# A change to a kernel

A Trainium2 kernel in raw Bass. Each change is traced through the code before it is run; then its result is given, and at the end why.

## The inputs

From the reference program:

~~~python
D_MODEL = 1024
BATCH = 1
SEQ = 128
DEPTH = 1
DEC_BATCH = 1
DEC_SEQ = 1024
PAST_LEN = 128
GRID_W = 64
N_HEADS = 16
HEAD_DIM = 64
D_RWKV = N_HEADS * HEAD_DIM
D_CONV = D_MODEL
CONV_W = 3
D_DECAY_LORA = 64
D_AAA_LORA = 64
D_GATE_LORA = 128
D_FF = 4 * D_MODEL
N_BRANCH = 2
D_IN_PROJ = 3 * D_RWKV + 2 * D_DECAY_LORA + 2 * D_AAA_LORA + D_GATE_LORA + 3 * D_CONV + N_BRANCH * D_MODEL
EPS = 1e-6
LNX_EPS = 64e-5
kernel_name = 'bidir_rwkv7_shortconv_flow_step'
_drawn_inputs = setup_inputs
def setup_inputs(seed: int = 0) -> dict:
    key = jax.random.key(seed)
    ks = jax.random.split(key, 32)
    def nrm(i, shape, scale):
        return scale * jax.random.normal(ks[i], shape, dtype=jnp.float32)
    st_shape = (DEC_BATCH, DEPTH, N_HEADS, HEAD_DIM, HEAD_DIM)
    return {
        'x_prompt': nrm(0, (BATCH, SEQ, D_MODEL), 1.0),
        'x_sample': nrm(1, (DEC_BATCH, DEC_SEQ, D_MODEL), 1.0),
        'state_rwkv_fwd': nrm(2, st_shape, 0.5),
        'state_rwkv_bwd': nrm(3, st_shape, 0.5),
        'c': nrm(4, (DEC_BATCH, D_MODEL), 1.0),
        'c_ctx': nrm(5, (D_MODEL,), 1.0),
        'norm1_g': 1.0 + nrm(6, (DEPTH, D_MODEL), 0.05),
        'norm2_g': 1.0 + nrm(7, (DEPTH, D_MODEL), 0.05),
        'w_ada': nrm(8, (DEPTH, D_MODEL, 6 * D_MODEL), 0.5 * D_MODEL ** -0.5),
        'b_ada': nrm(9, (DEPTH, 6 * D_MODEL), 0.02),
        'w_in': nrm(10, (DEPTH, D_MODEL, D_IN_PROJ), D_MODEL ** -0.5),
        'w0': -1.0 + nrm(11, (DEPTH, 2, D_RWKV), 0.3),
        'w2': nrm(12, (DEPTH, 2, D_DECAY_LORA, D_RWKV), 0.1),
        'a0': nrm(13, (DEPTH, 2, D_RWKV), 0.1),
        'a2': nrm(14, (DEPTH, 2, D_AAA_LORA, D_RWKV), 0.5 * D_AAA_LORA ** -0.5),
        'g2': nrm(15, (DEPTH, D_GATE_LORA, D_RWKV), D_GATE_LORA ** -0.5),
        'k_k': 0.85 + nrm(16, (DEPTH, D_RWKV), 0.05),
        'k_a': 1.0 + nrm(17, (DEPTH, D_RWKV), 0.05),
        'r_k': nrm(18, (DEPTH, N_HEADS, HEAD_DIM), 0.1),
        'lnx_w': 1.0 + nrm(19, (DEPTH, D_RWKV), 0.05),
        'lnx_b': nrm(20, (DEPTH, D_RWKV), 0.02),
        'conv_w': nrm(21, (DEPTH, CONV_W, D_CONV), CONV_W ** -0.5),
        'w_pa': nrm(22, (DEPTH, D_RWKV, D_MODEL), D_RWKV ** -0.5),
        'w_pb': nrm(23, (DEPTH, D_CONV, D_MODEL), D_CONV ** -0.5),
        'w_o': nrm(24, (DEPTH, D_MODEL, D_MODEL), D_MODEL ** -0.5),
        'w_ff1': nrm(25, (DEPTH, D_MODEL, D_FF), D_MODEL ** -0.5),
        'w_ff2': nrm(26, (DEPTH, D_FF, D_MODEL), D_FF ** -0.5),
        'final_norm_g': 1.0 + nrm(27, (D_MODEL,), 0.05),
    }
def setup_inputs(seed=0):
    import zlib
    import numpy as np
    out = dict(_drawn_inputs(seed))
    spreads = {}
    factors = {'state_rwkv_fwd': 8.0,
     'state_rwkv_bwd': 8.0,
     'k_k': 22.925,
     'lnx_w': 8.0,
     'lnx_b': 42.744,
     'norm2_g': 3.048}
    for name, (base, spread) in spreads.items():
        noise = np.random.default_rng([zlib.crc32(name.encode()), seed]).standard_normal(out[name].shape)
        drawn = base * np.exp(spread * noise) if base else spread * noise
        out[name] = __import__('jax').numpy.asarray(drawn.astype(out[name].dtype))
    for name, factor in factors.items():
        out[name] = (out[name] * factor).astype(out[name].dtype)
    return out
~~~

## The kernel

This version passes the check below. Parts that the changes do not touch are left out, as marked.

~~~python
from contextlib import ExitStack
import concourse.bass as bass
from concourse import mybir
F32 = mybir.dt.float32
BF16 = mybir.dt.bfloat16
F32R = mybir.dt.float32r
ALU = mybir.AluOpType
ACT = mybir.ActivationFunctionType
P = 128
D = 1024
KT = D // P
LAT, CTX = 1024, 128
# ... lines 13 to 15 left out
C = 128
NC_LAT = LAT // C
NC = T // C
PAIRS = 8
HD = 64
# ... lines 21 to 69 left out
        self.at = {x: n for n, x in enumerate(order)}
# ... lines 71 to 89 left out
UNITS = PAIRS * NC
SETS = 5
LOADS = 5
TOKS = 4
FIN_ORDER = [3, 4, 2, 5, 1, 6, 0, 7, 8]
# ... lines 95 to 105 left out
def finals(s):
    p, j = divmod(s, NC)
    if s < 0 or s >= UNITS:
        return []
    if j > 4:
        return [(p, FIN_ORDER[j - 5], NC * p + j - 5)]
    return [(p - 1, FIN_ORDER[4 + j], NC * (p - 1) + 4 + j)] if p else []
TAIL = [(PAIRS - 1, FIN_ORDER[i], NC * (PAIRS - 1) + i) for i in range(4, NC)]
class Chain:
    def __init__(self, eng, sem):
        self.eng, self.sem, self.n = eng, sem, 0
    def step(self, ins):
        ins.then_inc(self.sem, 1)
        self.n += 1
    def settle(self):
        self.eng.wait_ge(self.sem, self.n)
def flow_step(nc, xs, xp, wblocks, pack, packl, vecs, csil_in, consts, gfin, y_out, yp_out, st_out):
    ctx = ExitStack()
    with ctx:
        def sem(name):
            return ctx.enter_context(nc.semaphore(name))
# ... lines 127 to 132 left out
        banks = [gbank[:, 0, :], gbank[:, 1, :]]
        banks += [ctx.enter_context(nc.psum_tensor(f"bank{i}", [P, 512], F32)) for i in range(2, 4)]
        inv = ctx.enter_context(nc.psum_tensor("inv", [P, 2, 512], F32))
        ser = ctx.enter_context(nc.psum_tensor("ser", [P, 2, 512], F32))
        banks += [inv[:, 0, :], inv[:, 1, :], ser[:, 0, :], ser[:, 1, :]]
        def sb(st, name, shape, dt=F32):
            return st.enter_context(nc.sbuf_tensor(name, shape, dt))
        ring = [sb(ctx, f"ring{s}", [P, KT, P]) for s in range(RING)]
        wsp = [[sb(ctx, f"wsp{x}{q}", [P, KT, P], F32R) for x in range(2)] for q in range(2)]
        ident = sb(ctx, "ident", [P, P])
        bones = sb(ctx, "bones", [P, P])
        ones = sb(ctx, "ones", [P, P])
        sel = sb(ctx, "sel", [P, 2])
        mods = sb(ctx, "mods", [P, 48, 2])
        csil = sb(ctx, "csil", [P, KT, 2])
        eps_t = sb(ctx, "eps_t", [P, 2])
        vec = sb(ctx, "vec", [P, 48 + 16])
# ... lines 150 to 186 left out
        sc = ExitStack()
        gmat = [sb(sc, f"gmat{q}", [P, 2, 2, 4, P]) for q in range(SETS)]
        xt = sb(sc, "xt", [P, 4, 2, HD])
        ltc = [sb(sc, f"ltc{q}", [P, 2, HD]) for q in range(3)]
        lm = [[sb(sc, f"lm{q}{lev}", [P, 2, HD]) for lev in range(LEVELS - 1)] for q in range(2)]
        m1t = [sb(sc, f"m1t{q}", [P, 2, HD]) for q in range(2)]
        tc, xtb, p1 = (sb(sc, n, [P, 2, 2, HD]) for n in ("tc", "xtb", "p1"))
        ur = sb(sc, "ur", [P, 2, 2, HD])
        up = sb(sc, "up", [P, 2, 2, HD])
        stg = sb(sc, "stg", [P, 2, HD])
        sfin = sb(sc, "sfin", [P, 2, HD])
        ub = [sb(sc, f"ub{q}", [P, 2, 4, C]) for q in range(LOADS)]
        vb = [sb(sc, f"vb{q}", [P, 2, P]) for q in range(LOADS)]
        tok = [sb(sc, f"tok{q}", [P, 2, 4, HD]) for q in range(TOKS)]
# ... lines 201 to 207 stand in the diff
        pair_x0 = ExitStack()
        pair_st.close()
        x0 = sb(pair_x0, "x0", [P, NC, D])
        pair_x0.close()
        later = ExitStack()
# ... lines 213 to 245 left out
        frs = sb(fin, "frs", [P, NC])
        fin.close()
        names = """mul1_ok x_in held_in cst_in mask_in pro_full pro_act pro_dve xt_out0 xt_out1 cst_ok ss_ok rs_a1 xnrm_ok csil_a csil_ok ada1_full
            mrow1_ok mt1_full xlo_dve xlo_pool wsplit_hi wsplit_lo gl_ok pk_in half_ok fill_full kksq_ok logw_ok lw_ok kf_ok exp_ok op_ok kd_ok prod_ok conv_ok bon_ok
            so_ar00 so_ar01 so_ar10 so_ar11 so_bk00 so_bk01 so_bk10 so_bk11 so_v so_f xb_out ga_out gb_out
# ... lines 251 to 257 stand in the diff
        w_full = [ctx.enter_context(nc.semaphore(f"w_full{s}")) for s in range(RING)]
        bon_in = [ctx.enter_context(nc.semaphore(f"bon_in{s}")) for s in range(5)]
        u_in = [ctx.enter_context(nc.semaphore(f"u_in{s}")) for s in range(LOADS)]
        ev = {e: ctx.enter_context(nc.semaphore(f"emptied_by_{e}")) for e in "AD"}
        MIX_FILLS, WO_FILLS, FF_FILLS = 6 * KT, 3 * KT, 3 * (HB + KT)
# ... lines 263 to 265 left out
        def cols(cg):
            return slice(cg * GN, (cg + 1) * GN)
        def heads(x):
            return x.rearrange("p (h v) -> p h v", h=2)
        def two(x):
            return x.unsqueeze(1).to_broadcast([x.shape[0], 2, x.shape[1]])
        halves_of = [slice(0, HD), slice(HD, P)]
        def at_level(s, i):
            both = [(v, lev) for v, lev in ((s + 2, i), (s + 1, 3 + i)) if 0 <= v < UNITS]
# ... lines 275 to 277 left out
        def sums(n):
            return min(n, 3 * UNITS + 2)
        def place_of(v):
            return 2 * (v % 2) + v // 2 % 2
        def pick(at):
            return slice(at[0], at[-1] + 1, at[-1] - at[0] if len(at) == 2 else 1)
        def streams(both):
            return slice(both[0][0] % 2, both[-1][0] % 2 + 1)
        def xt_of(both):
            return xt[:, pick([place_of(v) for v, lev in both]), :, :]
        def levels_of(both):
            at = [lev for v, lev in both]
# ... lines 290 to 296 left out
        def _(sp):
# ... lines 298 to 303 left out
            sp.dma_start(vec[:], vecs).then_inc(S["cst_in"], 16)
# ... lines 305 to 354 left out
            def unit_in(v):
# ... lines 356 to 360 left out
                if v >= LOADS:
                    sp.wait_ge(S["y_full"], v - LOADS + 1)
                for d in range(2):
                    sp.dma_start(ub[q][:, d, :, :], op_d[p, d, chunk(d, j)]).then_inc(u_in[q], 16)
                    sp.dma_start(vb[q][:, d, :], v_d[p, chunk(d, j)]).then_inc(u_in[q], 16)
            def pl_load(p):
                if p >= 2:
                    sp.wait_ge(S["xa_ok"], NC * (p - 1))
                sp.dma_start(pl[p % 2][:], packl[p]).then_inc(S[f"pl_in{p % 2}"], 16)
            def bonus_in(p, c, n):
                if n >= 5:
                    sp.wait_ge(S["xa_ok"], n - 4)
                sp.dma_start(fbon[:, n % 5, :], bon_d[p, :, c * C:(c + 1) * C]).then_inc(bon_in[n % 5], 16)
# ... lines 374 to 383 left out
            for s in range(UNITS):
# ... lines 385 to 389 left out
                if j == 3:
                    for x in range(4):
                        b = N_MOD0 + 4 * p + x
                        sp.wait_ge(S["ada_full"], 4 * p + x + 1)
                        load(b + RING)
                for q, c, n in finals(s - 1):
                    sp.wait_ge(S["xa_ok"], n + 1)
                    sp.dma_start(xa_d[q, :, c * C:(c + 1) * C], yf[q % 2][:, c * C:(c + 1) * C]).then_inc(S[f"xa_out{q % 2}"], 16)
# ... lines 398 to 408 left out
            for q, c, n in finals(UNITS - 1) + TAIL:
                sp.wait_ge(S["xa_ok"], n + 1)
                sp.dma_start(xa_d[q, :, c * C:(c + 1) * C], yf[q % 2][:, c * C:(c + 1) * C]).then_inc(S[f"xa_out{q % 2}"], 16)
# ... lines 412 to 416 left out
        def _(pool):
# ... lines 418 to 433 left out
            def start_inverse(v, part):
                q, g = v % 3, gmat[v % SETS]
                if part == 0:
                    pool.wait_ge(S["gram_ok"], 2 * v + 2)
# ... lines 438 to 452 left out
            def triangles(v):
                for n, b in enumerate(halves_of):
                    for d in range(2):
                        GT(tt[v % 2][b, d, :, b], xt[b, place_of(v), :, :], two(ttm[b, d, :]), ALU.mult).then_inc(S["tri_ok"], 1)
                    pool.wait_ge(S["tri_ok"], 4 * v + 2 * n + 2)
            def there(v):
                return 0 <= v < UNITS
# ... lines 460 to 477 left out
            pool.wait_ge(S["xa_ok"], UNITS)
# ... lines 479 to 517 left out
        def _(pe):
            def mm(out, lhsT, rhs, start, stop):
                return nc.tensor.matmul(out, lhsT, rhs, start=start, stop=stop)
# ... lines 521 to 584 left out
            def single(p, name, lhsT, rhs):
                for cg in range(G):
                    mm(free_bank(p, name, cg)[:, :GN], lhsT, rhs[:, cols(cg)], True, True).then_inc(S["fill_full"], 1)
# ... lines 588 to 598 left out
            for p in range(PAIRS):
                pe.wait_ge(S["pk_in"], 16 * p + 16)
                for name, cg in LOW_RANK:
                    d = int(name[1])
                    ds = slice(d * HD, (d + 1) * HD)
                    at, src = (PK_W2, wl) if name[0] == "w" else (PK_A2, al)
                    o = free_bank(p, name, cg)
                    mm(o[:, :GN], pk[ds, at + d * P:at + (d + 1) * P], src[ds, cols(cg)], True, True).then_inc(S["fill_full"], 1)
                for name in AFTER:
                    if name in STREAM:
                        project(p, name, split_block(p, name))
                    elif name == "ks":
                        pe.wait_ge(S["kksq_ok"], p + 1)
                        single(p, name, bones[:], kd[1])
                    elif name == "bon":
                        pe.wait_ge(S["prod_ok"], p + 1)
                        single(p, name, bones[:], kd[0])
                    else:
                        pe.wait_ge(ev["A"], FL.emptied(p, "v")[1])
                        for cg in range(G):
                            o = free_bank(p, name, cg)
                            for i in range(G):
                                t = G * cg + i
                                ins = nc.tensor.transpose(o[:, i * P:(i + 1) * P], vf[:, t * C:(t + 1) * C], ident[:])
# ... lines 623 to 642 stand in the diff
                    for h in range(2):
                        hs = halves_of[h]
                        for b in halves_of:
                            ins = mm(banks[h][b, y * HD:(y + 1) * HD], ub[v % LOADS][hs, y // 2, 2 + y % 2, b], ident[hs, hs], True, True)
                ins.then_inc(S["tok_full"], 1)
            def first_turn(v):
                pe.wait_ge(S["m1_ok"], v + 1)
                if v:
                    pe.wait_ge(S["xt0_ok"], v)
                p, j = divmod(v - 3, NC)
                if p >= 0 and j == 3:
                    pe.wait_ge(S["mrow_ok"], p + 1)
                for h in range(2):
                    for b in halves_of:
                        ins = mm(banks[3][b, h * HD:(h + 1) * HD], m1t[v % 2][b, h, :], ident[b, b], True, True)
                ins.then_inc(S["x0_full"], 1)
            def turn(s, i):
# ... lines 660 to 662 left out
                if i == 0 and there(s):
                    pe.wait_ge(S["tt_ok"], s + 1)
                if i == 0 and there(s + 2):
                    pe.wait_ge(S["xt0_ok"], s + 3)
                for v, lev in both:
                    x = v % 2
                    for h in range(2):
                        for i in range(2):
                            b = halves_of[i]
                            ins = mm(inv[halves_of[h], i, x * HD:(x + 1) * HD], xt[b, place_of(v), h, :], ident[b, b], True, True)
# ... lines 673 to 709 left out
            def ur_state(u):
                (p, j), q = divmod(u, NC), u % LOADS
                serial_free(u)
                if j < NC_LAT:
                    pe.wait_ge(S["s_ok"], 2 * (NC_LAT * p + j + 1))
                    for d in range(2):
                        for h in range(2):
                            hs = halves_of[h]
                            for b in halves_of:
                                mm(ser[b, h, d * HD:(d + 1) * HD], ub[q][hs, d, 0, b], state[d][j % 2][hs, :], d == 0, False)
            def serial_ur(u):
                j, q, g = u % NC, u % LOADS, gmat[u % SETS]
                for d in range(2):
                    for h in range(2):
                        for b in halves_of:
                            ins = mm(ser[b, h, d * HD:(d + 1) * HD], g[:, d, h, 2, b], vb[q][:, d, halves_of[h]], j == NC_LAT and d == 0, d == 1)
                ins.then_inc(S["ur_full"], 1)
            def serial_u(u):
                pe.wait_ge(S["tri_ok"], 4 * u + 4)
                pe.wait_ge(S["tt_ok"], u + 1)
                pe.wait_ge(S["ur_ok"], u + 1)
# ... lines 731 to 756 stand in the diff
                j, q, g = u % NC, u % LOADS, gmat[u % SETS]
                for x, part in enumerate((1, 3)):
                    for d in range(2):
                        for h in range(2):
                            hs = halves_of[h]
                            first = j == NC_LAT and x == 0 and d == 0
                            last = x == 1 and d == 1
                            ins = mm(ser[hs, 1, y_at(j, d)], vb[q][:, d, hs] if x else up[:, h, d, :], g[:, d, h, part, :], first, last)
                ins.then_inc(S["y_full"], 1)
            def place(n, k):
                i = n - TAIL[0][2]
                if i < 0:
                    return banks[2][:, k * P:(k + 1) * P]
                return banks[(0, 4, 2)[k] + i // 4][:, (i % 4) * P:(i % 4 + 1) * P]
            def mean(p, c, n):
                name, seen = y_seen(NC * p + (max(c, NC_LAT - 1 - c) if c < NC_LAT else NC_LAT))
                pe.wait_ge(S[name], seen)
                if 0 < n < TAIL[0][2]:
                    pe.wait_ge(S["xa_ok"], n)
# ... lines 776 to 786 stand in the diff
                    pe.wait_ge(S["yc_ok"], n + 1)
                for b in halves_of:
                    ins = mm(place(n, 2)[b, :], pl[p % 2][:, PL_G2 + b.start:PL_G2 + b.stop], gl[:, c * C:(c + 1) * C], True, True)
                ins.then_inc(S["gate_full"], 1)
            def modulation(g):
                w = [weights(N_MOD0 + 4 * g + x)[:, :, :].rearrange("p k o -> p (k o)") for x in range(4)]
                pe.wait_ge(S["xt0_ok"], min(NC * g + 6, UNITS))
                modulation_tiles(banks[3], w, S["ada_full"])
            def modulation_turned(g):
                pe.wait_ge(S["mrow_ok"], g + 1)
                if g:
                    pe.wait_ge(S["yc_ok"], finals(NC * g + 3)[0][2] + 1)
                for b in range(4):
                    ins = mm(banks[2][:, 3 * P + 2 * b:3 * P + 2 * b + 2], mrow[:, b * P:(b + 1) * P], sel[:], True, True)
                ins.then_inc(S["mt_full"], 1)
            def there(v):
                return 0 <= v < UNITS
            for s in range(-4, UNITS):
                p, j = divmod(s, NC)
                for i in range(3):
# ... lines 807 to 858 stand in the diff
                    pe.wait_ge(S["wl_ok"], it * per_b + (b + 1))
                hi, lo = wsp[b % 2]
                for cg in range(G):
                    n = n0 + cg
                    pe.wait_ge(S["o_free"], it * per_it + n + 1)
                    if ready:
                        pe.wait_ge(S[ready[0]], it * ready[1] + (ready[2] + cg + 1))
                    for k, kw in enumerate(ks):
                        o = banks[n % WAVE][:, :GN]
                        mm(o, hi[:, kw, :], x[0][:, k, cols(cg)], k == 0, False)
                        mm(o, hi[:, kw, :], x[1][:, k, cols(cg)], False, False)
                        ins = mm(o, lo[:, kw, :], x[0][:, k, cols(cg)], False, k == len(ks) - 1)
                    ins.then_inc(S["o_full"], 1)
            def first_wave(b, x, ready):
# ... lines 873 to 875 left out
                for k in range(KT):
                    pe.wait_ge(S["xl_ok"], ready + k + 1)
                    for cg in range(G):
                        o = banks[(G * b + cg) % WAVE][:, :GN]
                        mm(o, hi[:, k, :], x[0][:, k, cols(cg)], k == 0, False)
                        mm(o, hi[:, k, :], x[1][:, k, cols(cg)], False, False)
                        ins = mm(o, lo[:, k, :], x[0][:, k, cols(cg)], False, k == KT - 1)
# ... lines 883 to 896 left out
            for cg in range(G):
                mm(banks[cg][:, :GN], ones[:], acc[:, cols(cg)], True, True).then_inc(S["sum_full"], 1)
# ... lines 899 to 929 left out
        def _(act):
# ... lines 931 to 936 left out
            A(cth[:], csil[:], ACT.Tanh, scale=0.5).then_inc(S["csil_a"], 1)
# ... lines 938 to 942 left out
            A(rs1[:], ss1[:], ACT.Sqrt, scale=1.0 / D, bias=eps_t[:, 0:1]).then_inc(S["rs_a1"], 1)
            for c in range(KT):
                if c >= 2:
                    act.wait_ge(S[f"xt_out{c % 2}"], 16 * (c // 2))
                for cg in range(G):
                    n = G * c + cg
                    act.wait_ge(S["pro_full"], n + 1)
                    A(xt_s[:, c % 2, cols(cg)], banks[n % WAVE][:, :GN], ACT.Copy).then_inc(S["pro_act"], 1)
            def split_high(s, used=None):
# ... lines 952 to 955 left out
                A(wsp[s % 2][0][:], ring[slot][:], ACT.Copy).then_inc(S["wsplit_hi"], 1)
            act.wait_ge(S["mul1_ok"], 1)
            for c in range(KT):
                for cg in range(G):
                    n = G * (KT + c) + cg
                    act.wait_ge(S["pro_full"], n + 1)
                    for a, b, kind in kinds(cg):
                        ins = A(xn_hi[:, c, a:b], banks[n % WAVE][:, a - cg * GN:b - cg * GN], ACT.Identity,
                                scale=mul1[:, c, kind:kind + 1], bias=mods[:, c, kind:kind + 1])
# ... lines 965 to 978 left out
            def k_factor(p, d):
# ... lines 980 to 982 left out
                A(kd[d][:], bk0[d][:], ACT.Identity, scale=half[:, 4:5], bias=half[:, 5:6]).then_inc(S["kf_ok"], 1)
            def decays(p, d):
# ... lines 985 to 987 left out
                A(bk1[d][:], ar1[d][:], ACT.Exp, scale=-1.0).then_inc(S["exp_ok"], 1)
# ... lines 989 to 996 left out
            for p in range(PAIRS):
                act.wait_ge(S["half_ok"], p + 1)
                for kind in "wa":
# ... lines 1000 to 1002 left out
                    for name, cg in LOW_RANK:
                        if name[0] == kind:
# ... lines 1005 to 1008 left out
                            A(dst[:, cols(cg)], banks[FL.bank(p, name, cg)][:, :GN], ACT.Tanh, scale=0.5, bias=half[:, b:b + 1]).then_inc(ev["A"], 1)
                for d in range(2):
                    own(p, f"w{d}")
                    A(ar0[d][:], ar0[d][:], ACT.Copy, scale=-0.5 * DECAY, bias=-0.5 * DECAY).then_inc(S["logw_ok"], 1)
# ... lines 1013 to 1018 left out
                A(kd[1][:], kt[:], ACT.Square, scale=pk[:, PK_VEC + V_KK:PK_VEC + V_KK + 1]).then_inc(S["kksq_ok"], 1)
# ... lines 1020 to 1037 left out
                empty(p, "vt", lambda cg: vn[:, cols(cg)], ACT.Copy)
                next_split(p, "cb")
                act.wait_ge(S["conv_ok"], p + 1)
                empty(p, "za", lambda cg: cct[:, cols(cg)], ACT.Tanh, scale=0.5)
                next_split(p, "za")
                act.wait_ge(S["xb_out"], 16 * p + 16)
                empty(p, "zb", lambda cg: cv[:, cols(cg)], ACT.Tanh, scale=0.5)
                next_split(p, "zb")
            def tokens(v):
                act.wait_ge(S["tok_full"], v + 1)
                A(tok[v % TOKS][:].rearrange("p h y c -> p h (y c)"), gbank[:, :, 0:4 * HD], ACT.Copy).then_inc(S["tok_ok"], 1)
            def product_out(s, i):
# ... lines 1050 to 1052 left out
                A(p1[:, :, x, :].rearrange("p i s t -> p i (s t)"), inv[:, :, P + x.start * HD:P + x.stop * HD], ACT.Copy).then_inc(S["p1_ok"], 1)
            def last_blocks(v, n):
                a, b = halves_of
                at = slice(2 * P + v % 2 * HD, 2 * P + (v % 2 + 1) * HD)
                act.wait_ge(S["xt_ok"], sums(n + 1))
                act.wait_ge(S["dt_full"], n + 1)
                A(tt[v % 2][a, 0, :, b], inv[a, :, at], ACT.Copy)
                A(tt[v % 2][b, 1, :, a], inv[b, :, at], ACT.Copy).then_inc(S["tt_ok"], 1)
            def ur_out(u):
                act.wait_ge(S["ur_full"], u + 1)
# ... lines 1063 to 1069 stand in the diff
                    act.wait_ge(S["y_full"], u + 1)
                    if p >= 2:
                        act.wait_ge(S[f"xa_out{p % 2}"], 16 * NC * (p // 2))
                    y = a3(yf[p % 2][:])
# ... lines 1074 to 1082 stand in the diff
            def deviation(p, c, n):
# ... lines 1084 to 1102 stand in the diff
                        if i == 2:
# ... lines 1104 to 1118 stand in the diff
            for x in TAIL:
                deviation(*x)
            def high(b, it=0, per=0, before=0):
                slot = (N_MIX0 + b) % RING
                act.wait_ge(w_full[slot], it * (16 * per // RING) + 16 * ((N_MIX0 + b) // RING + 1))
                if before is not None:
                    act.wait_ge(S["o_full"], before)
                A(wsp[b % 2][0][:], ring[slot][:], ACT.Copy).then_inc(S["wh_ok"], 1)
            act.wait_ge(S["xa_ok"], UNITS)
            act.wait_ge(S["b_in"], 16 * KT)
            high(0, before=None)
            for k in range(KT):
                A(xb_hi[:, k, :], xb[:, k, :], ACT.Copy).then_inc(S["xh_ok"], 1)
# ... lines 1132 to 1136 left out
            for k in range(KT):
                A(xa_hi[:, k, :], xa[:, k, :], ACT.Copy).then_inc(S["xh_ok"], 1)
            high(N_BRANCH + 1, before=G * N_BRANCH)
            for m in range(KT):
                if m + 1 < KT:
                    high(N_BRANCH + m + 2, before=G * (N_BRANCH + m + 1))
                for cg in range(G):
                    act.wait_ge(S["raw_ok"], G * m + cg + 1)
                    A(mix_hi[:, m, cols(cg)], mix_raw[:, m, cols(cg)], ACT.Copy).then_inc(S["hi_ok"], 1)
# ... lines 1146 to 1151 left out
            for cg in range(G):
                act.wait_ge(S["sum_full"], cg + 1)
                A(rs2[:, cols(cg)], banks[cg][:, :GN], ACT.Sqrt, scale=1.0 / D, bias=eps_t[:, 0:1]).then_inc(S["rs_a2"], 1)
            for m in range(KT):
                act.wait_ge(S["xs_ok"], m + 1)
                for a, b, kind in ((0, LAT, 0), (LAT, T, 1)):
                    ins = A(xn2_raw[:, m, a:b], xn2_raw[:, m, a:b], ACT.Identity,
                            scale=mul2[:, m, kind:kind + 1], bias=mods[:, 24 + m, kind:kind + 1])
                ins.then_inc(S["raw2_ok"], 1)
                act.wait_ge(S["raw2_ok"], m + 1)
                A(xn2_hi[:, m, :], xn2_raw[:, m, :], ACT.Copy).then_inc(S["n2hi_ok"], 1)
            n_ff = MIX_FILLS + WO_FILLS
            def hidden(it, s):
                for cg in range(G):
                    act.wait_ge(S["hsq_ok"], G * HB * it + (G * s + cg + 1))
                    A(hid_hi[:, s, cols(cg)], hsq[:, (G * s + cg) % 2, :], ACT.Copy).then_inc(S["hhi_ok"], 1)
# ... lines 1168 to 1177 left out
            for t in range(NC):
# ... lines 1179 to 1182 left out
                A(frs[:, t:t + 1], fss[:, t, 0:1], ACT.Sqrt, scale=1.0 / D, bias=eps_t[:, 0:1]).then_inc(S["fin_std"], 1)
        @block.vector
        def _(dve):
            V = nc.vector
            ch = Chain(dve, S["dve_chain"])
            mul, add, sub = ALU.mult, ALU.add, ALU.subtract
            stt = V.scalar_tensor_tensor
            def bc(x, n):
                return x.to_broadcast([P, x.shape[1], n]) if len(x.shape) == 3 else x.unsqueeze(2).to_broadcast([P, x.shape[1], n])
            ch.step(V.memset(eps_t[:, 0:1], EPS))
            ch.step(V.memset(csil_w[:], 0.0))
            V.memset(eps_t[:, 1:2], LNX_EPS).then_inc(S["cst_ok"], 1)
# ... lines 1195 to 1220 left out
            V.tensor_tensor(mul1[:], mul1[:], bc(vec[:, 48:56], 2), mul).then_inc(S["mul1_ok"], 1)
# ... lines 1222 to 1247 left out
            def halves(p):
# ... lines 1249 to 1251 left out
                V.tensor_scalar(half[:, 5:6], par(V_KA), -0.5, 1.0, mul, add).then_inc(S["half_ok"], 1)
# ... lines 1253 to 1288 left out
            V.tensor_scalar(gl[:], gl[:], 0.5, 0.5, mul, add).then_inc(S["gl_ok"], 1)
            for p in range(PAIRS):
# ... lines 1291 to 1324 left out
                stt(o2[:, :, 0:CTX - 1], u2[:, :, 1:CTX], par(V_CONV + 2), o2[:, :, 0:CTX - 1], mul, add).then_inc(S["conv_ok"], 1)
# ... lines 1326 to 1343 left out
            V.memset(tt[1][:], 0.0).then_inc(S["zero_ok"], 1)
            dve.wait_ge(S["zero_ok"], 1)
            ch.settle()
            def gram(v, d):
                dve.wait_ge(S["gram_full"], 2 * v + d + 1)
                V.tensor_tensor(gmat[v % SETS][:, d, :, :, :].rearrange("p h x t -> p h (x t)"), gbank[:, :, :],
                                gmask[:, d:d + 1, :].to_broadcast([P, 2, 4 * P]), mul).then_inc(S["gram_ok"], 1)
            def first_sum(v):
                dve.wait_ge(S["x0_full"], v + 1)
                V.tensor_tensor(xt[:, place_of(v), :, :], heads(banks[3][:, 0:P]), two(i64[:]), add).then_inc(S["xt0_ok"], 1)
# ... lines 1354 to 1359 left out
            def summed(s, i):
# ... lines 1361 to 1363 left out
                if more:
                    x = streams(more)
                    o = inv[:, :, 2 * P + x.start * HD:2 * P + x.stop * HD].rearrange("p h (s t) -> p s h t", t=HD)
                    V.tensor_tensor(xt_of(more), o, xt_of(more), add).then_inc(S["xt_ok"], 1)
# ... lines 1368 to 1372 left out
            def carried(u):
                p, j = divmod(u, NC)
                if j < NC_LAT - 1:
                    dve.wait_ge(S["s_ok"], 2 * (NC_LAT * p + j + 1))
                    for d in range(2):
                        c = chunk(d, j)
                        ch.step(V.tensor_scalar(stg[:, d, :], state[d][j % 2][:], gstep[:, p, d, c:c + 1], None, mul))
            def states(u):
# ... lines 1381 to 1383 left out
                dve.wait_ge(S["s_full"], NC_LAT * p + min(j, NC_LAT - 1) + 1)
                if j < NC_LAT:
                    ch.settle()
                elif p:
# ... lines 1388 to 1394 stand in the diff
                        V.tensor_scalar(sfin[:, d, :], o, emid[:, p, d, c:c + 1], None, mul).then_inc(S["sf_ok"], 1)
            def y_add(u):
                p, j = divmod(u, NC)
                if not y_by_act(j):
                    dve.wait_ge(S["y_full"], u + 1)
                    dve.wait_ge(S["ya_ok"], 5 * p + 4)
                    y = a3(yf[p % 2][:])[:, NC_LAT - 1 - j:j + 1:2 * j + 1 - NC_LAT, :]
                    V.tensor_tensor(y, ser[:, 1, 2 * P:4 * P].rearrange("p (n t) -> p n t", t=P), y, add).then_inc(S["yd_ok"], 1)
            def place(n, k):
                i = n - TAIL[0][2]
                if i < 0:
                    return banks[2][:, k * P:(k + 1) * P]
                return banks[(0, 4, 2)[k] + i // 4][:, (i % 4) * P:(i % 4 + 1) * P]
            def centred(p, c, n):
# ... lines 1409 to 1420 stand in the diff
                ch.step(stt(y, y, pl[p % 2][:, PL_W:PL_W + 1], fbon[:, n % 5, :], mul, add))
                ch.settle()
                dve.wait_ge(S["gate_full"], n + 1)
                stt(y, y, pl[p % 2][:, PL_B:PL_B + 1], place(n, 2), add, mul).then_inc(S["xa_ok"], 1)
            def there(v):
                return 0 <= v < UNITS
            first_state(0)
            for s in range(-4, UNITS):
                p, j = divmod(s, NC)
# ... lines 1430 to 1435 stand in the diff
                        gram(s + 3, 1)
                    if i == 1:
                        for x in finals(s - 1):
                            scaled(*x)
                        if there(s):
                            carried(s)
                    if i == 2:
                        for x in finals(s):
                            centred(*x)
                        if there(s + 4):
                            gram(s + 4, 0)
                        if there(s + 3):
                            first_sum(s + 3)
                    if at_level(s, i):
                        summed(s, i)
                    if i == 2 and there(s):
# ... lines 1452 to 1466 stand in the diff
            dve.wait_ge(S["ada_ok"], N_MODS)
            ch.settle()
            ch.step(V.tensor_scalar(mul2[:], mods[:, 32:40, :], 1.0, None, add))
            ch.settle()
            ch.step(V.tensor_tensor(mul2[:], mul2[:], bc(vec[:, 56:64], 2), mul))
            V.tensor_scalar(hgt1[:], mods[:, 16:24, :], 0.5, None, mul).then_inc(S["o_free"], WAVE)
            dve.wait_ge(S["o_free"], WAVE)
            ch.settle()
# ... lines 1475 to 1477 left out
            for x, (raw, hi, lo) in enumerate(((xb, xb_hi, xb_lo), (xa, xa_hi, xa_lo))):
# ... lines 1479 to 1481 left out
                for m in range(KT):
                    w = N_BRANCH * x + m
                    dve.wait_ge(S[f"gt_in{w % 4}"], 16 * (w // 4 + 1))
                    for cg in range(G):
# ... lines 1486 to 1488 left out
                        gate = gate_slots[:, w % 4, cols(cg)]
                        if x == 0:
                            stt(part, gate, 1.0, banks[n % WAVE][:, :GN], add, mul).then_inc(S["o_free"], 1)
                        else:
                            if m or cg:
                                dve.wait_ge(S["raw_ok"], G * m + cg)
                            stt(mtmp[:], gate, 1.0, banks[n % WAVE][:, :GN], add, mul).then_inc(S["o_free"], 1)
                            dve.wait_ge(S["o_free"], WAVE + n + 1)
                            V.tensor_tensor(part, part, mtmp[:], add).then_inc(S["raw_ok"], 1)
# ... lines 1498 to 1501 left out
            with dve.Fori(0, KT // 4) as i:
                for s in range(4):
# ... lines 1504 to 1513 left out
                    V.tensor_tensor(acc, acc, sq2[:, s % 2, :], add).then_inc(S["acc_ok"], 1)
# ... lines 1515 to 1551 left out
            for t in range(NC):
                dve.wait_ge(S["fin_sq"], 2 * t + 2)
                V.tensor_tensor(fss[:, t, 0:1], fss[:, t, 0:1], fss[:, t, 1:2], add).then_inc(S["fin_sum"], 1)
# ... lines 1555 to 1560 left out
def constants():
# ... lines 1562 to 1570 left out
    for lev in range(LEVELS):
# ... lines 1572 to 1574 left out
        for x in range(lev, 9, LEVELS):
            k[:, K_TRI + x * HD:K_TRI + (x + 1) * HD] = blocks(same & np.where(blk[:, None] % 2 == 0, tri[0], tri[1]))
            for b in range(2):
                at = K_T5 + (2 * x + b) * HD
# ... lines 1579 to 1643 left out
    ins = [nc.dram_tensor(n, a.shape, mybir.dt.from_np(a.dtype), kind="ExternalInput").ap() for n, a in arrays.items()]
# ... lines 1645 to 1650 left out
~~~

## The check

Each version is built for the chip and then run in the instruction-level simulator with its race detector on. The run must end, and the outputs must be finite and agree with the reference within bounds. A version can fail by a data race, a semaphore race, a deadlock, NaN or inf, wrong values, a read of memory that it has not written, or a refusal by the build. The simulator fills memory that was never written with NaN and refuses most reads of bytes that still belong to an earlier tile.

## Change 1, to the kernel above

~~~diff
--- before.py
+++ after.py
@@ -201,7 +201,8 @@
         tt = [sb(sc, f"tt{q}", [P, 2, 2, P]) for q in range(2)]
         state = [[sb(sc, f"state{d}{q}", [P, HD]) for q in range(2)] for d in range(2)]
         yf = [sb(sc, f"yf{q}", [P, T]) for q in range(2)]
-        fbon, fsq, fstd = (sb(sc, n, [P, 5, C]) for n in ("fbon", "fsq", "fstd"))
+        fbon, fsq = (sb(sc, n, [P, 5, C]) for n in ("fbon", "fsq"))
+        fstd = sb(sc, "fstd", [P, 5, 2])
         mrow = sb(sc, "mrow", [P, MG])
         pl = [sb(sc, f"pl{q}", [P, PL]) for q in range(2)]
         sc.close()
@@ -251,7 +252,7 @@
             gram_full gram_ok m1_ok x0_full tok_full tok_ok xt0_ok lm0_ok lm1_ok lm2_ok lm3_ok lm4_ok tri_ok zero_ok
             tr_full tc_ok p1_full p1_ok dt_full xt_ok tt_ok xtb_ok
             ur_full ur_ok u_full u_ok s_full y_full s_ok ya_ok yd_ok sf_ok sf_out pl_in0 pl_in1
-            mu_full yc_ok ysq_ok var_full std_ok gate_full xa_ok xa_out0 xa_out1 ada_full mrow_ok mt_full ada_ok
+            mu_full yc_ok ysq_ok var_full std_ok rec_ok spread_full gate_full xa_ok xa_out0 xa_out1 ada_full mrow_ok mt_full ada_ok
             dve_chain pool_chain a_in b_in gt_in0 gt_in1 gt_in2 gt_in3 xh_ok xl_ok xt_in0 xt_in1 wh_ok wl_ok o_full o_free raw_ok hi_ok mix_ok sq_ok acc_ok
             sum_full rs_a2 xs_ok raw2_ok n2hi_ok n2_ok hsq_ok hhi_ok h_ok fin_full fin_sq fin_sum fin_std fin_free fin_out gf_in""".split()
         S = {n: ctx.enter_context(nc.semaphore(n)) for n in names}
@@ -623,20 +624,23 @@
                             ins.then_inc(S["fill_full"], 1)
             for e in "AD":
                 pe.wait_ge(ev[e], max(n for x, n in FL.count if x == e))
-            def gram(v, d):
+            def gram(v, d, pieces):
                 q = v % LOADS
-                if d == 0:
-                    pe.wait_ge(u_in[q], 64 * (v // LOADS + 1))
-                if d:
-                    pe.wait_ge(S["gram_ok"], 2 * v + 1)
-                elif v:
-                    pe.wait_ge(S["tok_ok"], v)
-                for at, still, moving in ((slice(0, P), 0, slice(2, 3)), (slice(P, 2 * P), 2, slice(1, 2)), (slice(2 * P, 4 * P), 3, slice(0, 2))):
+                if 0 in pieces:
+                    if d:
+                        pe.wait_ge(S["gram_ok"], 2 * v + 1)
+                    else:
+                        pe.wait_ge(u_in[q], 64 * (v // LOADS + 1))
+                        if v:
+                            pe.wait_ge(S["tok_ok"], v)
+                for x in pieces:
+                    at, still, moving = ((slice(0, P), 0, slice(2, 3)), (slice(P, 2 * P), 2, slice(1, 2)), (slice(2 * P, 4 * P), 3, slice(0, 2)))[x]
                     for h in range(2):
                         hs = halves_of[h]
                         for b in halves_of:
                             ins = mm(banks[h][b, at], ub[q][hs, d, still, b], ub[q][hs, d, moving, :].rearrange("p a t -> p (a t)"), True, True)
-                ins.then_inc(S["gram_full"], 1)
+                if 2 in pieces:
+                    ins.then_inc(S["gram_full"], 1)
             def token_major(v):
                 pe.wait_ge(S["gram_ok"], 2 * v + 2)
                 for y in range(4):
@@ -731,26 +735,27 @@
                 for d in range(2):
                     for h in range(2):
                         for b in halves_of:
-                            ins = mm(ser[b, h, P + d * HD:P + (d + 1) * HD], tt[u % 2][:, d, h, b], ur[:, h, d, :], True, True)
+                            ins = mm(ser[b, 0, P + (2 * h + d) * HD:P + (2 * h + d + 1) * HD], tt[u % 2][:, d, h, b], ur[:, h, d, :], True, True)
                 ins.then_inc(S["u_full"], 1)
             def y_at(j, d):
                 return slice((2 + y_place(d, j)) * P, (3 + y_place(d, j)) * P)
             def y_state(u):
                 j, q = u % NC, u % LOADS
-                pe.wait_ge(S["u_ok"], u + 1)
+                pe.wait_ge(S["ur_ok"], u + 1)
                 if j < NC_LAT:
                     for d in range(2):
                         for hs in halves_of:
                             mm(ser[hs, 1, y_at(j, d)], state[d][j % 2][hs, :], ub[q][hs, d, 1, :], d == 0, False)
             def serial_s(u):
                 j, q = u % NC, u % LOADS
+                pe.wait_ge(S["u_ok"], u + 1)
                 pe.wait_ge(S["tok_ok"], u + 1)
                 if j != NC_LAT - 1:
                     for d in range(2):
                         for x in range(2):
                             for h in range(2):
                                 hs = halves_of[h]
-                                ins = mm(ser[hs, 0, 2 * P + d * HD:2 * P + (d + 1) * HD], tok[u % TOKS][:, h, 2 * d + x, :],
+                                ins = mm(ser[hs, 0, 3 * P + d * HD:3 * P + (d + 1) * HD], tok[u % TOKS][:, h, 2 * d + x, :],
                                          vb[q][:, d, hs] if x else up[:, h, d, :], x == 0, x == 1)
                     ins.then_inc(S["s_full"], 1)
             def serial_y(u):
@@ -776,11 +781,19 @@
                 for hs in halves_of:
                     ins = mm(place(n, 0)[hs, :], bones[hs, hs], yf[p % 2][hs, c * C:(c + 1) * C], True, True)
                 ins.then_inc(S["mu_full"], 1)
+            def column(n):
+                i = n - TAIL[0][2]
+                return banks[2][:, 4 * P - 2:4 * P] if i < 0 else ser[:, 1, 2 * i:2 * i + 2]
             def variance(p, c, n):
                 pe.wait_ge(S["ysq_ok"], n + 1)
-                for hs in halves_of:
-                    ins = mm(place(n, 1)[hs, :], bones[hs, hs], fsq[hs, n % 5, :], True, True)
+                for b in halves_of:
+                    ins = mm(column(n)[b, :], fsq[:, n % 5, b], bones[:, 0:P:HD], True, True)
                 ins.then_inc(S["var_full"], 1)
+            def spread(p, c, n):
+                pe.wait_ge(S["rec_ok"], n + 1)
+                for h in range(2):
+                    ins = mm(place(n, 1)[halves_of[h], :], fstd[:, n % 5, h:h + 1].to_broadcast([P, HD]), ident[:], True, True)
+                ins.then_inc(S["spread_full"], 1)
             def gate(p, c, n):
                 pe.wait_ge(S[f"pl_in{p % 2}"], 16 * (p // 2 + 1))
                 if n < TAIL[0][2]:
@@ -807,52 +820,60 @@
                     inverses = at_level(s, i)
                     if inverses:
                         turn(s, i)
-                    if i == 0 and there(s + 3):
-                        gram(s + 3, 1)
-                    if i == 1 and there(s + 3):
-                        token_major(s + 3)
-                    if i == 2 and there(s + 4):
-                        gram(s + 4, 0)
-                    if i == 2 and there(s + 3):
-                        first_turn(s + 3)
-                    if i == 0 and there(s):
-                        ur_state(s)
-                    if i == 2 and there(s):
+                    if i == 0:
+                        if there(s + 3):
+                            gram(s + 3, 1, (0, 1, 2))
+                        if there(s):
+                            ur_state(s)
+                    if i == 1 and there(s):
                         y_state(s)
+                    if i == 2:
+                        if there(s + 4):
+                            gram(s + 4, 0, (2,))
+                        if there(s + 3):
+                            first_turn(s + 3)
                     if inverses:
                         left(s, i)
                     if there(s):
                         (serial_ur, serial_u, serial_s)[i](s)
+                    if i == 0:
+                        if there(s) and j == 4:
+                            pe.wait_ge(S["ada_ok"], p + 1)
+                        for x in finals(s - 1):
+                            spread(*x)
                     if inverses:
                         right(s, i)
-                    if i == 2 and there(s):
-                        serial_y(s)
-                    for x in finals(s):
-                        if i == 1:
+                    if i == 0 and there(s + 3):
+                        token_major(s + 3)
+                    if i == 1:
+                        for x in finals(s):
                             mean(*x)
-                    if i == 0 and there(s) and j == 4:
-                        pe.wait_ge(S["ada_ok"], p + 1)
-                    for x in finals(s - 1):
-                        if i == 0:
+                        if there(s + 4):
+                            gram(s + 4, 0, (0, 1))
+                    if i == 2:
+                        if there(s):
+                            serial_y(s)
+                        if there(s) and j == 3:
+                            modulation_turned(p)
+                        for x in finals(s):
                             gate(*x)
                             variance(*x)
                     if there(s) and j == 2 and i == 2:
                         modulation(p)
-                    if there(s) and j == 3 and i == 2:
-                        modulation_turned(p)
+            for x in finals(UNITS - 1):
+                spread(*x)
             pe.wait_ge(S["tok_ok"], UNITS)
             for x in TAIL:
                 mean(*x)
             pe.wait_ge(S["tt_ok"], UNITS)
-            for x in finals(UNITS - 1):
-                gate(*x)
-                variance(*x)
             pe.wait_ge(S["xa_ok"], TAIL[0][2])
             pe.wait_ge(S["xt0_ok"], UNITS)
             for x in TAIL:
                 gate(*x)
             for x in TAIL:
                 variance(*x)
+            for x in TAIL:
+                spread(*x)
             pe.wait_ge(S["xa_ok"], UNITS)
             def wave3(n0, it, per_it, b, per_b, ks, x, tail=0, ready=None):
                 if tail == 0:
@@ -1063,7 +1084,7 @@
                 A(ur[:].rearrange("p h d t -> p h (d t)"), ser[:, :, 0:P], ACT.Copy).then_inc(S["ur_ok"], 1)
             def u_out(u):
                 act.wait_ge(S["u_full"], u + 1)
-                A(up[:].rearrange("p h d t -> p h (d t)"), ser[:, :, P:2 * P], ACT.Copy).then_inc(S["u_ok"], 1)
+                A(up[:].rearrange("p h d t -> p (h d t)"), ser[:, 0, P:3 * P], ACT.Copy).then_inc(S["u_ok"], 1)
             def y_out(u):
                 p, j = divmod(u, NC)
                 if y_by_act(j):
@@ -1074,9 +1095,9 @@
                     y = y[:, j:NC_LAT - j:NC_LAT - 1 - 2 * j, :] if j < NC_LAT else y[:, j:j + 1, :]
                     n = y.shape[1]
                     A(y, ser[:, 1, 2 * P:(2 + n) * P].rearrange("p (n t) -> p n t", t=P), ACT.Copy).then_inc(S["ya_ok"], 1)
-            def place(n):
+            def column(n):
                 i = n - TAIL[0][2]
-                return banks[2][:, P:2 * P] if i < 0 else banks[4 + i // 4][:, (i % 4) * P:(i % 4 + 1) * P]
+                return banks[2][:, 4 * P - 2:4 * P] if i < 0 else ser[:, 1, 2 * i:2 * i + 2]
             def squares_of(p, c, n):
                 act.wait_ge(S["yc_ok"], n + 1)
                 A(fsq[:, n % 5, :], yf[p % 2][:, c * C:(c + 1) * C], ACT.Square).then_inc(S["ysq_ok"], 1)
@@ -1084,19 +1105,22 @@
                 act.wait_ge(S["var_full"], n + 1)
                 if n >= 5:
                     act.wait_ge(S["xa_ok"], n - 4)
-                A(fstd[:, n % 5, :], place(n), ACT.Sqrt, scale=1.0 / HD, bias=eps_t[:, 1:2]).then_inc(S["std_ok"], 1)
+                A(fstd[:, n % 5, :], column(n), ACT.Sqrt, scale=1.0 / HD, bias=eps_t[:, 1:2]).then_inc(S["std_ok"], 1)
             def there(v):
                 return 0 <= v < UNITS
             act.wait_ge(S["zero_ok"], 1)
             for s in range(-4, UNITS):
                 p, j = divmod(s, NC)
                 for i in range(3):
-                    if i == 0 and there(s - 1):
-                        y_out(s - 1)
+                    if i == 0:
+                        for x in finals(s - 1):
+                            deviation(*x)
+                        if there(s - 1):
+                            y_out(s - 1)
+                    if i == 1 and there(s + 3):
+                        tokens(s + 3)
                     if at_level(s, i):
                         product_out(s, i)
-                    if i == 1 and there(s + 3):
-                        tokens(s + 3)
                     if there(s) and i < 2:
                         (ur_out, u_out)[i](s)
                     for x in finals(s):
@@ -1104,15 +1128,12 @@
                             squares_of(*x)
                     if i == 2 and there(s + 1):
                         last_blocks(s + 1, round_of(s, i))
-                    for x in finals(s - 1):
-                        if i == 0:
-                            deviation(*x)
                     if there(s) and j == 3 and i == 0:
                         act.wait_ge(S["ada_full"], 4 * p + 4)
                         A(mrow[:], banks[3][:, :], ACT.Copy).then_inc(S["mrow_ok"], 1)
-            y_out(UNITS - 1)
             for x in finals(UNITS - 1):
                 deviation(*x)
+            y_out(UNITS - 1)
             for x in TAIL:
                 squares_of(*x)
             act.wait_ge(S["var_full"], UNITS)
@@ -1388,7 +1409,7 @@
                     dve.wait_ge(S["sf_out"], 32 * p)
                 for d in range(2):
                     c = chunk(d, j)
-                    o = ser[:, 0, 2 * P + d * HD:2 * P + (d + 1) * HD]
+                    o = ser[:, 0, 3 * P + d * HD:3 * P + (d + 1) * HD]
                     if j < NC_LAT:
                         stt(state[d][1 - j % 2][:], o, gstep[:, p, d, c:c + 1], stg[:, d, :], mul, add).then_inc(S["s_ok"], 1)
                     else:
@@ -1409,12 +1430,13 @@
                 dve.wait_ge(S["mu_full"], n + 1)
                 y = yf[p % 2][:, c * C:(c + 1) * C]
                 stt(y, place(n, 0), -1.0 / HD, y, mul, add).then_inc(S["yc_ok"], 1)
+            def reciprocal(p, c, n):
+                dve.wait_ge(S["std_ok"], n + 1)
+                V.reciprocal(fstd[:, n % 5, :], fstd[:, n % 5, :]).then_inc(S["rec_ok"], 1)
             def scaled(p, c, n):
-                y, std = yf[p % 2][:, c * C:(c + 1) * C], fstd[:, n % 5, :]
-                dve.wait_ge(S["std_ok"], n + 1)
-                ch.step(V.reciprocal(std, std))
-                ch.settle()
-                ch.step(V.tensor_tensor(y, y, std, mul))
+                y = yf[p % 2][:, c * C:(c + 1) * C]
+                dve.wait_ge(S["spread_full"], n + 1)
+                ch.step(V.tensor_tensor(y, y, place(n, 1), mul))
                 ch.settle()
                 dve.wait_ge(bon_in[n % 5], 16 * (n // 5 + 1))
                 dve.wait_ge(S[f"pl_in{p % 2}"], 16 * (p // 2 + 1))
@@ -1430,6 +1452,13 @@
                 for i in range(3):
                     if at_level(s, i):
                         turned(s, i)
+                    if i == 0:
+                        for x in finals(s - 1):
+                            reciprocal(*x)
+                    if there(s) and j == 4 and i == 0:
+                        dve.wait_ge(S["mt_full"], p + 1)
+                        V.tensor_tensor(mods[:, 4 * p + 16:4 * p + 20, :], banks[2][:, 3 * P:3 * P + 8].rearrange("p (b c) -> p b c", c=2),
+                                        bc(vec[:, 4 * p + 16:4 * p + 20], 2), add).then_inc(S["ada_ok"], 1)
                     if i == 0 and there(s - 1):
                         y_add(s - 1)
                     if i == 0 and there(s + 3):
@@ -1452,15 +1481,14 @@
                         states(s)
                         if j == NC_LAT and p + 1 < PAIRS:
                             first_state(p + 1)
-                    if there(s) and j == 4 and i == 0:
-                        dve.wait_ge(S["mt_full"], p + 1)
-                        V.tensor_tensor(mods[:, 4 * p + 16:4 * p + 20, :], banks[2][:, 3 * P:3 * P + 8].rearrange("p (b c) -> p b c", c=2),
-                                        bc(vec[:, 4 * p + 16:4 * p + 20], 2), add).then_inc(S["ada_ok"], 1)
             for x in finals(UNITS - 1):
+                reciprocal(*x)
                 scaled(*x)
             dve.wait_ge(S["mu_full"], UNITS)
             for x in TAIL:
                 centred(*x)
+            for x in TAIL:
+                reciprocal(*x)
             dve.wait_ge(S["gate_full"], UNITS)
             for x in TAIL:
                 scaled(*x)
~~~

### Trace

**Step 1. The hunks, in order.**
- SBUF: `fstd` shrinks from [P,5,C] to [P,5,2].
- Semaphores: `rec_ok` and `spread_full` are new.
- PE `gram` takes `pieces`. It touches gbank (banks 0 and 1), `gram_ok`, `tok_ok`, `u_in` and `gram_full`.
- PE `serial_u` writes only ser bank 0, columns P:3P. `y_state` waits `ur_ok`. `serial_s` waits `u_ok` and writes ser bank 0 at 3P.
- PE `variance` writes `column(n)`, two columns. `spread` is new and writes `place(n, 1)`.
- PE loop order: `y_state` moves to i=1, `token_major` to i=0, `gate`/`variance` to i=2 of the same step, and `modulation_turned` before them. The tail gains a loop of `spread`.
- ACT: `u_out` reads ser bank 0; `column` replaces `place`; `deviation` goes first at i=0 and `tokens` comes before `product_out`.
- DVE: `states` reads 3P; `reciprocal` is split off; `scaled` reads `place(n, 1)` in PSUM; the `mods` update moves earlier; the tail gains a loop of `reciprocal`.

**Step 2. Layout of the serial banks.** In ser bank 0, ur takes 0:128, u takes 128 + (2h+d)·64 up to 384, and s takes 384:512. `up` is flattened as `(h d t)`, index 2h+d, which matches `ser[:, 0, P:3P]`, 256 columns. The writer and reader of s both use `3 * P + d * HD`. No overlap exists.

**Step 3. Do the written bits of y survive?** `y_state` at i=1 opens bank 7 with `d == 0` as start, and `serial_y` accumulates at i=2. The Trainium skill's PSUM page says a starting matmul clears the bits of the whole bank on its quadrants. Between the two come `serial_u` and `serial_s`, both with starts, and both now write `ser[..., 0, ...]`, bank 6. `column` uses bank 7 only for n≥67, after the loop. The y bits stay set.

**Step 4. Reads of banks 6 and 7 against the PE.** `ur_out` reads both banks; `y_state` waits `ur_ok` u+1 before writing bank 7, and `serial_u` waits it before bank 6. `u_out` reads bank 6 and `serial_s` waits `u_ok` before writing it. `serial_y` reads `up` after that wait on the same queue. DVE `states` reads bank 6 while `serial_y` writes bank 7, which is another bank. `serial_free` is not printed and not changed.

**Step 5. `gram` in pieces.** At s=-4, i=1, `gram(0, 0, (0, 1))` waits `u_in[0]` ≥ 64; piece 2 follows at i=2 and increments `gram_full` to 1. At s=-3, i=0, `gram(0, 1, ...)` waits `gram_ok` 1, then `token_major(0)` waits `gram_ok` 2. At i=1, ACT `tokens(0)` raises `tok_ok` to 1 and PE `gram(1, 0, (0, 1))` waits for 1. At s=30, `gram(34, 0, (0, 1))` waits `tok_ok` 34, given by `tokens(33)`. At s=67 the last one is v=71. Nothing else writes banks 0 and 1 between the pieces.

**Step 6. Arithmetic of the new normalisation.** `variance`: lhsT `fsq[:, n%5, b]` is [128,64], rhs `bones[:, 0:P:HD]` is [128,2]; the output row is a time and the output column a head. `bones` as a head-block matrix fits its use in `single(p, "ks", ...)`; its construction is not printed. `deviation` gives sqrt(sum/64 + eps) as [P,2]. `spread`: lhsT is `fstd[:, n%5, h:h+1]` broadcast to [128,64] and rhs is `ident`, so out[m,t] = fstd[t,h]. Output partitions start at 0 and 64. `scaled` takes one PSUM input and one SBUF input into SBUF, as the Trainium skill's PSUM page allows. Values agree with the old formula.

**Step 7. Bank 2 in the loop.** Regions: mean 0:128, spread 128:256, gate 256:384, mt 384:392, column 510:512. For n=10:
- `mean` waits `xa_ok` 10, so every DVE read for n=9 is over.
- `gate` waits `yc_ok` 11, after the DVE read of the mean.
- `variance` follows; ACT reads after `var_full` 11, and the PE's next write to the bank, `spread`, waits `rec_ok` 11, which follows `std_ok` 11.
- `scaled` reads after `spread_full` 11, and the next `mean` waits `xa_ok` 11.

Could the mt read meet `gate` and `variance`, which follow `modulation_turned`? At j=4 DVE first runs `reciprocal` for finals(s-1), which needs `std_ok`, hence `var_full`, hence both writes are done. For p=0, finals(3) is empty and neither is issued. `spread` then waits `ada_ok`. Clean.

**Step 8. Cycles at i=0 and i=2.** ACT `deviation` needs `var_full` from the PE's previous i=2. DVE `reciprocal` needs that, and PE `spread` needs `rec_ok`. DVE `gram(s+3, 1)` follows, and `token_major` waits for it last. `y_add(s-1)` needs `y_full` s, already issued. At i=2, `gate` needs `centred`, fed by `mean` at i=1; `variance` needs `squares_of`, behind `product_out(s, 2)`, which is fed by PE `left` issued earlier. `modulation_turned(1)` waits `yc_ok` 8, from finals(12), n=7, centred in the same step. No cycle shows. `fstd` slots are reused behind `xa_ok` n-4.

**Step 9. The tail, n=67 to 71.** `place(n, 1)` is `banks[4 + i // 4]`: n=67 to 70 give i=0 to 3, all in bank 4; n=71 is in bank 5. Before `centred`, DVE waits `mu_full` UNITS, so all writes to banks 0 and 1 are over. Before `deviation`, ACT waits `var_full` UNITS, so the bank 7 columns are all written. Before `scaled`, DVE waits `gate_full` UNITS, which covers banks 2 and 3. What covers bank 4?

PE: `for x in TAIL: spread(*x)`, each waiting only `rec_ok` n+1. DVE: five reciprocals bring `rec_ok` to 72, then `scaled(67)` waits `spread_full` ≥ 68 and reads bank 4, columns 0:128. The PE, having finished spread(67), needs only `rec_ok` 69, already met, and writes spread(68) into bank 4, columns 128:256, then 69 and 70. No wait places these writes before the read of `scaled(67)`, since `spread_full` 68 says nothing of them; none places them after it, since `spread` waits no `xa_ok`. `gate_full` was complete before the first spread.

Both sides cover all four quadrants. The PSUM page states that a TensorE write and a VectorE read in one bank and quadrant collide even at disjoint columns. Each spread is two fp32 matmuls of 128 columns, while each reciprocal covers two elements, so actual overlap is likely too.

**Step 10. The rest of the tail.** spread(66) waits `rec_ok` 67 and writes bank 2; the tail gates wait `xa_ok` 67. Variance in bank 7 comes after the means, whose `y_seen` waits cover the last y reads. Banks 4 and 5 are free through `tt_ok` UNITS. Nothing earlier fails.

**Step 11. Weighing.** Layout, bits, loop ordering and values hold. The one open place is the tail: PE `spread(68..70)` against DVE `scaled(67..69)` in PSUM bank 4, unordered by any semaphore. The forecast is a race report on that bank, near the end of the bidirectional stage.

Verdict before the run: it fails with a data race (chance of passing: 12 in 100).

### Result

The version failed with a data race.

~~~text
PsumBankConflict: PSUM bank conflict (core 0): DVE READ(inv) and the earlier PE WRITE(inv) both use PSUM bank 4, partitions 0-31, and nothing orders them: the earlier instruction is PE instruction #17261 and engine DVE is only synchronized with PE instructions through #17256.
Prior Instruction I-24326 :  PE Matmult wait:S[rec_ok]>=71 out=[dt.float32@inv_set+384:[[1024, 64], [1, 128]]] in=[dt.float32@ident_set:[[128, 128], [1, 128]], dt.float32@fstd_set:[[10, 128], [0, 64]]] start_tensor_calc=True stop_tensor_calc=True tile_size=(128, 64) tile_position=(0, 0) 
Current Instruction I-34384 : DVE TensorTensor wait:S[spread_full]>=68 out=[dt.float32@yf1_set+128:[[1152, 128], [1, 128]]] in=[dt.float32@yf1_set+128:[[1152, 128], [1, 128]], dt.float32@inv_set:[[1024, 128], [1, 128]]] op=AluOpType.mult  update:S[dve_chain]++1
~~~

## Trying a fix

Step 9 found this fault. `rec_ok` >= 71 marks `spread(70)`, inv columns 384:512; `spread_full` >= 68 marks `scaled(67)` reading columns 0:128. Matmul #17256 ends `spread(67)`; #17261 is the first of `spread(70)`. DVE needs every tail spread before its first read.

~~~diff
--- before.py
+++ after.py
@@ -1491,4 +1491,5 @@
                 reciprocal(*x)
             dve.wait_ge(S["gate_full"], UNITS)
+            dve.wait_ge(S["spread_full"], UNITS)
             for x in TAIL:
                 scaled(*x)
~~~

With `spread_full` at 72, all ten tail spread matmuls are complete before `scaled(67)` reads bank 4. The spreads need only `rec_ok` up to 72, and the five reciprocals precede the new wait in the DVE's order, so no cycle arises. The count is 72 because finals and TAIL together cover n = 0 to 71. The remaining risk is a fault in left-out lines or in the later stage, which the first error hid. Chance of passing: 88 in 100.

The patched version passed the check.

The run confirms that one wait on `spread_full` closes the race and that no other fault shows in the simulator; the patched version was not run on a chip. It is a cure. "DVE needs every tail spread before its first read" is too strong: `spread(71)` writes bank 5, so 71 suffices for that read, and `scaled(71)` itself waits for 72. Holding each tail `spread` for `xa_ok` >= n is another place to mend.

## Why change 1 failed

The deciding rule is the one on the Trainium skill's PSUM page: two engines must be ordered when they share a bank and a quadrant, even at disjoint columns. Before the change `scaled` read the deviation from SBUF `fstd`, and ACT's `act.wait_ge(S["var_full"], UNITS)` came before the tail's reads of banks 4 and 5.

The page measured a TensorE write with a VectorE read of one bank and quadrant as `PSUM_COLLISION` and wrong read data, so on a chip the failing version is expected to raise that error or read wrong data when the two overlap; not run.

The trace in hindsight. The forecast was right. Step 9 decided it, and the reported pair, `spread(70)` against `scaled(67)`, is among those it listed.

Step 4 on `serial_free`, step 8 on `left` and `product_out`, and step 10 on `y_seen` rest partly on left-out lines; step 6 assumed the contents of `bones`. The patched version passes with only the added wait, so in the simulator it settles the doubts of steps 3 to 8 and step 10: written bits, loop races, cycles and values.

To carry over. When an operand moves from SBUF into PSUM slots that share a bank, and the producer loops over the slots on another engine, check that each read is ordered, before or after, with every write to another slot of the same bank and quadrant. The count of the read's own slot does not order the later writes. Waiting for the last write into the bank before the first read is one way, and holding each write until the earlier read is done is another.
